# A change to a kernel

A Trainium2 kernel in Tile for eight cores. Each change is traced through the code before it is run; then its result is given, and at the end why.

## The inputs

From the reference program:

~~~python
D_MODEL = 1024
BATCH = 1
SEQ = 2048
DEPTH = 1
CHUNK = 64
HEAD_DIM = 64
ROPE_THETA = 10000.0
EPS = 1e-6
NEG = -1e30
MIX_W = D_MODEL
SWA_WIDTH = MIX_W // 2
SWA_Q_HEADS = SWA_WIDTH // HEAD_DIM
SWA_KV_HEADS = 2
SWA_GROUP = SWA_Q_HEADS // SWA_KV_HEADS
SWA_WINDOW = 128
SWA_WIN_CHUNKS = SWA_WINDOW // CHUNK
DIFF_WIDTH = MIX_W - SWA_WIDTH
DIFF_V_DIM = 2 * HEAD_DIM
DIFF_HEADS = DIFF_WIDTH // DIFF_V_DIM
Q_BLOCK = 128
D_FF = -(-8 * D_MODEL // (3 * 256)) * 256
IN_WIDTHS = [SWA_Q_HEADS * HEAD_DIM, SWA_KV_HEADS * HEAD_DIM, SWA_KV_HEADS * HEAD_DIM,
             DIFF_HEADS * 2 * HEAD_DIM, DIFF_HEADS * 2 * HEAD_DIM, DIFF_HEADS * DIFF_V_DIM]
IN_W = sum(IN_WIDTHS)
IN_SPLITS = [int(v) for v in np.cumsum(IN_WIDTHS)[:-1]]
kernel_name = "hybrid_swa_sink_diff_attn_block"
_drawn_inputs = setup_float32
def setup_float32(seed: int = 0) -> dict:
    key = jax.random.key(0)
    ks = jax.random.split(key, 16)
    nrm = lambda k, shape, scale: jax.random.normal(k, shape, dtype=jnp.float32) * scale
    gain = lambda k, shape: 1.0 + 0.02 * jax.random.normal(k, shape, dtype=jnp.float32)
    return {
        "x": nrm(ks[0], (BATCH, SEQ, D_MODEL), 1.0),
        "w_in": nrm(ks[1], (DEPTH, D_MODEL, IN_W), D_MODEL ** -0.5),
        "swa_sinks": nrm(ks[2], (DEPTH, SWA_Q_HEADS), 1.0),
        "diff_lambda_q1": nrm(ks[3], (DEPTH, HEAD_DIM), 0.1),
        "diff_lambda_k1": nrm(ks[4], (DEPTH, HEAD_DIM), 0.1),
        "diff_lambda_q2": nrm(ks[5], (DEPTH, HEAD_DIM), 0.1),
        "diff_lambda_k2": nrm(ks[6], (DEPTH, HEAD_DIM), 0.1),
        "diff_subln": gain(ks[7], (DEPTH, DIFF_V_DIM)),
        "w_out": nrm(ks[8], (DEPTH, MIX_W, D_MODEL), MIX_W ** -0.5),
        "norm_mix_pre": gain(ks[9], (DEPTH, D_MODEL)),
        "norm_mix_post": gain(ks[10], (DEPTH, D_MODEL)),
        "norm_ffn_pre": gain(ks[11], (DEPTH, D_MODEL)),
        "norm_ffn_post": gain(ks[12], (DEPTH, D_MODEL)),
        "w_gate": nrm(ks[13], (DEPTH, D_MODEL, D_FF), D_MODEL ** -0.5),
        "w_up": nrm(ks[14], (DEPTH, D_MODEL, D_FF), D_MODEL ** -0.5),
        "w_down": nrm(ks[15], (DEPTH, D_FF, D_MODEL), D_FF ** -0.5),
    }
def setup_float32(seed=0):
    import zlib
    import numpy as np
    out = dict(_drawn_inputs(seed))
    spreads = {}
    factors = {'swa_sinks': 8.0,
     'diff_lambda_q2': 8.0,
     'diff_subln': 3.296,
     'norm_mix_post': 3.53,
     'norm_ffn_pre': 3.402,
     'norm_ffn_post': 5.009}
    for name, (base, spread) in spreads.items():
        noise = np.random.default_rng([zlib.crc32(name.encode()), seed]).standard_normal(out[name].shape)
        drawn = base * np.exp(spread * noise) if base else spread * noise
        out[name] = __import__('jax').numpy.asarray(drawn.astype(out[name].dtype))
    for name, factor in factors.items():
        out[name] = (out[name] * factor).astype(out[name].dtype)
    return out
def setup_inputs():
    return {k: jnp.asarray(v).astype(jnp.bfloat16) for k, v in setup_float32(0).items()}
~~~

## The kernel

This version passes the check below.

~~~python
import math
from contextlib import ExitStack
import numpy as np
import ml_dtypes
import concourse.bass as bass
from concourse import mybir
from concourse.libnrt import PhysicalAddress, get_dma_mask_from_physical, logical_to_physical_core_id
BF = mybir.dt.bfloat16
F32 = mybir.dt.float32
I32 = mybir.dt.int32
AF = mybir.ActivationFunctionType
OP = mybir.AluOpType
AX = mybir.AxisListType
PSUM = bass.MemoryType.PSUM
GROUPS = [list(range(8))]
D = 1024
DFF = 2816
EPS = 1e-6
NEG = -30000.0
BIG = -1.0e30
LOW, HIGH = 1.0e-26, 1.0e26
SCALE = 0.125
LAMBDA_INIT = 0.2
def input_shard_spec():
    return {}
def _tables():
    inv = (1.0 / (10000.0 ** (np.arange(0, 64, 2, dtype=np.float32) / 64))).astype(np.float32)
    ang = np.arange(2048, dtype=np.float32)[:, None] * inv[None, :]
    cos, sin = np.cos(ang), np.sin(ang)
    cosd = np.concatenate([cos, cos, cos, cos], axis=1).T
    sind = np.concatenate([sin, sin, sin, sin], axis=1).T
    rope = np.zeros((8, 128, 2, 4, 64), np.float32)
    mask = np.zeros((8, 128, 2), np.float32)
    for c in range(8):
        for i in range(4):
            own = (8 * i + c) * 64
            rope[c, :, 0, i] = cosd[:, own:own + 64]
            rope[c, :, 1, i] = sind[:, own:own + 64]
        mask[c, :, 0] = np.where(np.arange(128) // 16 <= c, 1.0, 0.0)
        if c == 0:
            mask[c, :64, 1] = NEG
    ident = np.eye(128, dtype=np.float32)
    perm = np.zeros((128, 128), np.float32)
    for b in (0, 64):
        for d in range(32):
            perm[b + d + 32, b + d] = -1.0
            perm[b + d, b + d + 32] = 1.0
    edge = np.zeros((8, 128, 68), np.float32)
    for c in range(8):
        for tq in range(2):
            e = edge[c, :, 32 * tq:32 * tq + 32].reshape(128, 4, 8)
            e[:64, 2 * tq, c + 1:] = BIG
            e[:64, 2 * tq + 1:] = BIG
            e[64:, 2 * tq + 1, c + 1:] = BIG
            e[64:, 2 * tq + 2:] = BIG
    edge[0, :, 64] = BIG
    const = np.stack([ident, perm], axis=1)
    bf = ml_dtypes.bfloat16
    return rope.reshape(8, 128, 512).astype(bf), mask, const.astype(bf), edge
def kernel(tc, ins, outs):
    nc = tc.nc
    out = outs[0][0]
    x = ins["x"][0]
    w_in = ins["w_in"][0].rearrange("(k p) n -> p k n", p=128)
    w_out = ins["w_out"][0]
    w_gate = ins["w_gate"][0].rearrange("(k p) n -> p k n", p=128)
    w_up = ins["w_up"][0].rearrange("(k p) n -> p k n", p=128)
    w_down = ins["w_down"][0].rearrange("(f p) n -> p f n", p=128)
    rope_np, mask_np, const_np, edge_np = _tables()
    rope_d = nc.inline_tensor(rope_np, name="rope_tab")
    mask_d = nc.inline_tensor(mask_np, name="mask_tab")
    edge_d = nc.inline_tensor(edge_np, name="edge_tab")
    const_d = nc.inline_tensor(const_np, name="const_tab")
    pid_act = nc.scalar.partition_id()
    pid_pl = nc.gpsimd.partition_id()
    with ExitStack() as st:
        pool = lambda name, bufs=1, **kw: st.enter_context(tc.tile_pool(name=name, bufs=bufs, **kw))
        per = pool("per")
        wpool = pool("w")
        slots = [wpool.tile([128, 4096], BF, name=f"w{n}") for n in range(11)]
        turn_w = [0]
        psx = pool("psx", 2, space=PSUM)
        psy = pool("psy", 2, space=PSUM)
        psb = pool("psb", 2, space=PSUM)
        small = pool("small", 4)
        turn = [0]
        def bank(name="ps", which=None):
            if which is None:
                turn[0] ^= 1
                which = turn[0]
            return (psx if which == 0 else psy).tile([128, 512], F32, tag="xy"[which], name=name)
        def wtile(shape):
            size = int(np.prod(shape[1:]))
            names = "abcd"[:len(shape) - 1]
            flat = slots[turn_w[0] % len(slots)][:, 0:size]
            turn_w[0] += 1
            return flat.rearrange(f"p ({' '.join(names)}) -> p {' '.join(names)}",
                                  **dict(zip(names, shape[1:])))
        const = per.tile([128, 2, 128], BF, name="const")
        ident, perm = const[:, 0, :], const[:, 1, :]
        x_own = per.tile([128, 2, D], BF, name="x_own")
        kall = per.tile([128, 8, 1024], BF, name="kall")
        vall = per.tile([128, 8, 2 * 516], BF, name="vall")
        mask = per.tile([128, 2], F32, name="mask")
        gains = per.tile([128, 17], F32, name="gains")
        gpost = per.tile([128, 2, D], BF, name="gpost")
        lam = per.tile([128, 2], F32, name="lam")
        esink = per.tile([128, 4], F32, name="esink")
        sums = per.tile([128, 32], F32, name="sums")
        odT = per.tile([128, 4, 256], BF, name="odT")
        oaT = per.tile([128, 4, 256], BF, name="oaT")
        pnr = pool("pnr", 1)
        st_p1 = ExitStack()
        atp = pool("atp")
        p1 = st_p1.enter_context(tc.tile_pool(name="p1", bufs=1))
        p1r = st_p1.enter_context(tc.tile_pool(name="p1r", bufs=3))
        rope = p1.tile([128, 2, 4, 64], BF, name="rope")
        raw_g = p1.tile([8, 128], BF, name="raw_g")
        raw_g2 = p1.tile([9, 128], BF, name="raw_g2")
        w_kd = wtile([128, 8, 512])
        nc.sync.dma_start(out=w_kd[:, :, 0:256], in_=w_in[:, :, 1280:1536])
        pid_sp = nc.sync.partition_id()
        for t in range(2):
            for i2 in range(2):
                eng, pid = ((nc.sync, pid_sp), (nc.scalar, pid_act))[i2]
                eng.dma_start(
                    out=x_own[64 * i2:64 * i2 + 64, t, :],
                    in_=x[bass.ds(pid * 64 + (2 * t + i2) * 512, 64), :])
        nc.gpsimd.dma_start(out=const[:], in_=const_d[:, :, :])
        nc.gpsimd.dma_start(out=raw_g[0:8, :], in_=ins["norm_mix_pre"][0].rearrange("(k p) -> k p", p=128))
        nc.gpsimd.dma_start(out=raw_g2[0:8, :], in_=ins["norm_ffn_pre"][0].rearrange("(k p) -> k p", p=128))
        nc.gpsimd.dma_start(out=raw_g2[8:9, :], in_=ins["diff_subln"][0:1, :])
        nc.gpsimd.dma_start(out=mask[:], in_=mask_d[bass.ds(pid_pl, 1), :, :].rearrange("o p n -> (o p) n"))
        def load_w(tile_ap, src):
            return nc.sync.dma_start(out=tile_ap, in_=src)
        load_w(w_kd[:, :, 256:512], w_in[:, :, 1536:1792])
        nc.sync.dma_start(out=rope[:].rearrange("p a i r -> p (a i r)"),
                          in_=rope_d[bass.ds(pid_sp, 1), :, :].rearrange("o p n -> (o p) n"))
        w_vd = wtile([128, 8, 512])
        for b in range(2):
            load_w(w_vd[:, 4 * b:4 * b + 4], w_in[:, 4 * b:4 * b + 4, 1792:2304])
        w_kva = wtile([128, 8, 256])
        load_w(w_kva[:], w_in[:, :, 512:768])
        w_qd = wtile([128, 8, 512])
        for b in range(2):
            load_w(w_qd[:, :, b * 256:b * 256 + 256], w_in[:, :, 768 + b * 256:1024 + b * 256])
        w_qa = wtile([128, 8, 512])
        load_w(w_qa[:], w_in[:, :, 0:512])
        lamv = p1.tile([128, 4, 64], BF, name="lamv")
        sink = p1.tile([128, 8], BF, name="sink")
        load_w(sink[:], ins["swa_sinks"][0:1, :].to_broadcast([128, 8]))
        for n, key in enumerate(["diff_lambda_q1", "diff_lambda_k1", "diff_lambda_q2", "diff_lambda_k2"]):
            load_w(lamv[:, n, :], ins[key][0:1, :].to_broadcast([128, 64]))
        kloc = atp.tile([128, 16, 4, 16], BF, name="kloc")
        vloc = atp.tile([128, 2, 4, 129], BF, name="vloc")
        qbd = atp.tile([128, 4, 2, 256], BF, name="qbd")
        qabd = atp.tile([128, 2, 4, 256], BF, name="qabd")
        kvx = atp.tile([128, 2, 4, 2, 64], BF, name="kvx")
        hT = atp.tile([128, 8, 256], BF, name="hT")
        kva_loc = hT[:, 0:2, :]
        x1 = atp.tile([128, 2, D], F32, name="x1")
        kva_all = x1[:].rearrange("p a n -> p (a n)").bitcast(BF).rearrange("p (r m) -> p r m", r=8)
        kax = kvx[:, 0]
        va = atp.tile([128, 4, 2, 65], BF, name="va")
        ptw = [atp.tile([128, 2, 4, 128], BF, name=f"ptw{n}") for n in range(3)]
        ptd = [atp.tile([128, 4, 4, 128], BF, name=f"ptd{n}") for n in range(2)]
        ones = atp.tile([128, 128], F32, name="ones")
        wz = p1.tile([128, 512], BF, name="wz")
        nc.vector.memset(wz[:], 0.0)
        nc.vector.memset(ones[:], 1.0)
        nc.vector.memset(vloc[:, :, :, 128:129], 1.0)
        nc.vector.memset(va[:, :, :, 64:65], 1.0)
        nc.vector.memset(qbd[:], 0.0)
        nc.vector.memset(qabd[:], 0.0)
        mhalf = atp.tile([128, 2], F32, name="mhalf")
        nc.vector.memset(mhalf[:], -0.5)
        def rstd_of(ss, n, plus=None):
            w = ss.shape[1]
            ms = small.tile([128, w], F32, tag="ms", name="ms")
            if plus is None:
                nc.vector.tensor_scalar(out=ms[:], in0=ss, scalar1=1.0 / n, scalar2=EPS, op0=OP.mult, op1=OP.add)
            else:
                tc.keep_in_program_order(nc.vector.scalar_tensor_tensor(
                    out=ms[:], in0=ss, scalar=1.0 / n, in1=plus, op0=OP.mult, op1=OP.add))
            y = small.tile([128, w], F32, tag="rs", name="rs")
            nc.gpsimd.tensor_tensor(out=y[:], in0=ms[:], in1=mhalf[:, 0:w], op=OP.pow)
            return y
        def rstd_halves(ss):
            part = small.tile([128, 1], F32, tag="part", name="part")
            nc.vector.tensor_scalar(out=part[:], in0=ss[:, 0:1], scalar1=1.0 / D, scalar2=EPS, op0=OP.mult, op1=OP.add)
            return rstd_of(ss[:, 1:2], D, plus=part[:])
        warm = psb.tile([128, 1024], F32, tag="b", name="warm")
        for n in range(8):
            nc.tensor.matmul(warm[:, 0:512], lhsT=wz[:, 0:128], rhs=wz[:], start=True, stop=True)
        def load_gains(raw, lo, n):
            gps_bf = bank("gps")[:].bitcast(BF)
            nc.tensor.transpose(gps_bf[:, 0:n], raw[:], ident[0:n, 0:n])
            nc.vector.tensor_copy(gains[:, lo:lo + n], gps_bf[:, 0:n])
        load_gains(raw_g, 0, 8)
        xo = p1.tile([128, 8, 256], BF, name="xo")
        scale_b = p1.tile([128, 256], F32, name="scale_b")
        rs_rows = {}
        sq_rows = {}
        def row_sq(xt, key, t):
            if t == 0:
                sq_rows[key] = small.tile([128, 2], F32, tag="ssx", name="ssx")
            junk = p1.tile([128, D], BF, tag="junk", name="junk")
            tc.keep_in_program_order(
                nc.scalar.activation(junk[:], xt[:, t, :], AF.Square, accum_out=sq_rows[key][:, t:t + 1]))
        def row_scale(xt, key):
            ss = sq_rows[key]
            r = rstd_of(ss[:], D)
            keep = p1.tile([128, 2], F32, name=f"keep{key}")
            nc.vector.tensor_copy(keep[:], r[:])
            dg = p1.tile([128, 2, 128], F32, name=f"diag{key}")
            for t in range(2):
                nc.vector.tensor_scalar(out=dg[:, t, :], in0=ident, scalar1=keep[:, t:t + 1], scalar2=None, op0=OP.mult)
            rs_rows[key] = keep
            return dg
        def scale_rope(dg):
            rb = bank("rb")
            for t in range(2):
                nc.tensor.matmul(rb[:, t * 128:(t + 1) * 128], lhsT=ones[:], rhs=dg[:, t, :], start=True, stop=True)
            nc.vector.tensor_tensor(
                out=rope[:], in0=rope[:],
                in1=rb[:, 0:256].rearrange("p (i r) -> p i r", i=4).unsqueeze(1).to_broadcast([128, 2, 4, 64]), op=OP.mult)
            nc.scalar.copy(scale_b[:], rb[:, 0:256])
        def transpose_x(xt, t):
            tp = bank("tp")
            tpb = tp[:].bitcast(BF).rearrange("p (k n) -> p k n", k=8)
            for k in range(8):
                nc.tensor.transpose(tpb[:, k, :], xt[:, t, k * 128:(k + 1) * 128], ident)
            return tpb
        KS = 6
        for t in range(2):
            tpb = transpose_x(x_own, t)
            nc.vector.tensor_tensor(
                out=xo[:, 0:KS, t * 128:(t + 1) * 128], in0=tpb[:, 0:KS],
                in1=gains[:, 0:KS].unsqueeze(2).to_broadcast([128, KS, 128]), op=OP.mult)
            if t == 0:
                row_sq(x_own, "o", 0)
            for k in range(KS, 8):
                tc.keep_in_program_order(
                    nc.scalar.activation(xo[:, k, t * 128:(t + 1) * 128], tpb[:, k], AF.Copy, scale=gains[:, k:k + 1]))
        row_sq(x_own, "o", 1)
        dg_own = row_scale(x_own, "o")
        for tl in ptd:
            tc.keep_in_program_order(nc.gpsimd.memset(tl[:, :, :, 0:64], 0.0))
        cos2 = rope[:, 0].unsqueeze(1).to_broadcast([128, 2, 4, 64])
        sin2 = rope[:, 1].unsqueeze(1).to_broadcast([128, 2, 4, 64])
        def rope_start(ps):
            w = ps.shape[1]
            qb = p1r.tile([128, 512], BF, tag="qb", name="qb")[:, 0:w]
            nc.scalar.copy(qb, ps)
            return qb
        def rope_end(qb, cosv, sinv, dims, write):
            w = qb.shape[1]
            rot = bank("rot")[:, 0:w]
            nc.tensor.matmul(rot, lhsT=perm, rhs=qb, start=True, stop=True)
            t1 = p1r.tile([128, 512], BF, tag="t1", name="t1")[:, 0:w]
            t2 = p1r.tile([128, 512], BF, tag="t2", name="t2")[:, 0:w]
            v = lambda ap: ap.rearrange(dims[0], **dims[1])
            nc.vector.tensor_tensor(out=v(t1), in0=v(qb), in1=cosv, op=OP.mult)
            nc.vector.tensor_tensor(out=v(t2), in0=v(rot), in1=sinv, op=OP.mult)
            write(t1, t2)
        own_dims = ("p (b i r) -> p b i r", dict(b=2, i=4))
        def proj_T(w, b):
            ps = bank("pq")
            for j in range(2):
                h = 2 * b + j
                for k in range(8):
                    nc.tensor.matmul(ps[:, j * 256:(j + 1) * 256], lhsT=w[:, k, h * 128:(h + 1) * 128],
                                     rhs=xo[:, k, :], start=(k == 0), stop=(k == 7))
            return rope_start(ps[:])
        def wr_kd(b):
            def wr(t1, t2):
                nc.vector.tensor_tensor(out=kloc[:, :, 2 * b:2 * b + 2, :].rearrange("p j h t -> p h t j"),
                                        in0=t1.rearrange("p (h t j) -> p h t j", h=2, t=16),
                                        in1=t2.rearrange("p (h t j) -> p h t j", h=2, t=16), op=OP.add)
            return wr
        def wr_q(dst, b):
            def wr(t1, t2):
                for e in range(2):
                    sl = slice(64 * e, 64 * e + 64)
                    nc.vector.tensor_tensor(out=dst(b, e),
                                            in0=t1[sl, :].rearrange("p (a n) -> p a n", a=2),
                                            in1=t2[sl, :].rearrange("p (a n) -> p a n", a=2), op=OP.add)
            return wr
        dst_qa = lambda b, e: qabd[64 * b:64 * b + 64, b, e::2, :]
        dst_qd = lambda b, e: qbd[64 * e:64 * e + 64, 2 * b:2 * b + 2, e, :]
        with tc.collective(replica_groups=GROUPS, shared_outs=[kall[:], vall[:], kva_all], sems=3) as cc:
            q0 = proj_T(w_kd, 0)
            scale_rope(dg_own)
            q1 = proj_T(w_kd, 1)
            rope_end(q0, cos2, sin2, own_dims, wr_kd(0))
            pv = [bank("pv", t) for t in range(2)]
            def project_v(b):
                for t in range(2):
                    for k in range(4 * b, 4 * b + 4):
                        nc.tensor.matmul(pv[t][:], lhsT=xo[:, k, t * 128:(t + 1) * 128], rhs=w_vd[:, k, :],
                                         start=(k == 0), stop=(k == 7))
            project_v(0)
            rope_end(q1, cos2, sin2, own_dims, wr_kd(1))
            project_v(1)
            inc = cc.remote_dma_broadcast_einops(
                kall[:], kloc[:].rearrange("p j h t -> p (j h t)"), remote_sem=cc.sems[0],
                repeat="R p m -> S p R m")
            for t in range(2):
                ps = pv[t]
                nc.scalar.activation(vloc[:, t, :, 0:128], ps[:].rearrange("p (h d) -> p h d", h=4), AF.Copy,
                                     scale=rs_rows["o"][:, t:t + 1])
            cc.remote_dma_broadcast_einops(
                vall[:], vloc[:].rearrange("p t h d -> p (t h d)"), remote_sem=cc.sems[1],
                repeat="R (x r) m -> S (R r) x m", sizes={"r": 16})
            ps = bank("pka")
            for s in range(2):
                for k in range(8):
                    nc.tensor.matmul(ps[:, s * 256:s * 256 + 256], lhsT=w_kva[:, k, s * 128:s * 128 + 128],
                                     rhs=xo[:, k, :], start=(k == 0), stop=(k == 7))
            kq = rope_start(ps[:, 0:256])
            nc.vector.tensor_tensor(out=kva_loc[:, 1, :], in0=ps[:, 256:512], in1=scale_b[:], op=OP.mult)
            q0 = proj_T(w_qd, 0)
            def wr_ka(t1, t2):
                nc.vector.tensor_tensor(out=kva_loc[:, 0, :], in0=t1, in1=t2, op=OP.add)
            rope_end(kq, rope[:, 0], rope[:, 1], ("p (i r) -> p i r", dict(i=4)), wr_ka)
            cc.remote_dma_broadcast_einops(
                kva_all, kva_loc.rearrange("p s n -> p (s n)"), remote_sem=cc.sems[2], repeat="R p m -> S p R m")
            sent = cc.last_trigger
            cc.wait_inc(cc.sems[0], inc, acquire=[kall[:]])
            cc.wait_inc(cc.sems[1], inc, acquire=[vall[:]])
            cc.wait_inc(cc.sems[2], inc, acquire=[kva_all])
        kview = kall[:].rearrange("p r (j n) -> p (r j) n", j=16)
        count = {"d": 0, "w": 0}
        def unit_scores(tq, hp, i, qs):
            diag = i == 2 * tq + 1
            w = 64 if diag else 128
            lo = tq * 128 + 128 - w
            sps = psb.tile([128, 1024], F32, tag="b", name="sps")
            for a, q in enumerate(qs):
                for hh in range(2):
                    h = 2 * hp + hh
                    o = (a * 2 + hh) * 2 * w
                    nc.tensor.matmul(sps[:, o:o + 2 * w], lhsT=kview[:, :, h * 16 + i * 4 + q],
                                     rhs=qbd[:, h, :, lo:lo + w], start=True, stop=True)
            if diag:
                pt = ptd[count["d"] % 2]
                count["d"] += 1
                view = pt[:, :, :, 64:128]
                masked = view
            else:
                pt = ptw[count["w"] % 3]
                count["w"] += 1
                view = pt[:]
                masked = pt[:, :, :, 0:64] if i == 2 * tq else None
            nc.scalar.activation(view, sps[:].rearrange("p (a b n) -> p a b n", b=4, n=w), AF.Exp, scale=SCALE)
            if masked is not None:
                nc.vector.tensor_scalar(out=masked, in0=masked, scalar1=3.0e38, scalar2=mask[:, 0:1],
                                        op0=OP.min, op1=OP.mult)
            return pt
        units = []
        for tq in range(2):
            for hp in range(2):
                us = [(tq, hp, i, (2 * z, 2 * z + 1)) for i in range(2 * tq + 1) for z in range(2)]
                us.append((tq, hp, 2 * tq + 1, (0, 1, 2, 3)))
                units += [(u, n == 0, n == len(us) - 1) for n, u in enumerate(us)]
        q1 = proj_T(w_qd, 1)
        rope_end(q0, cos2, sin2, own_dims, wr_q(dst_qd, 0))
        a0 = proj_T(w_qa, 0)
        rope_end(q1, cos2, sin2, own_dims, wr_q(dst_qd, 1))
        ahead = [unit_scores(*units[0][0])]
        a1 = proj_T(w_qa, 1)
        ahead.append(unit_scores(*units[1][0]))
        load_gains(raw_g2, 8, 9)
        nc.vector.tensor_scalar(out=gains[:, 16:17], in0=gains[:, 16:17], scalar1=1.0 - LAMBDA_INIT,
                                scalar2=None, op0=OP.mult)
        rope_end(a0, cos2, sin2, own_dims, wr_q(dst_qa, 0))
        rope_end(a1, cos2, sin2, own_dims, wr_q(dst_qa, 1))
        nc.gpsimd.tensor_copy(kvx[:, :, :, 1, :], kva_loc.rearrange("p s (i r) -> p s i r", i=4))
        halo = nc.s_assert_within(((pid_pl + 7) % 8) * 512 + ((pid_pl + 7) // 8) * 64 - 64, 0, 3584)
        nc.gpsimd.tensor_copy(
            kvx[:, :, :, 0, :],
            kva_all.rearrange("p n m -> p (n m)")[:, bass.ds(halo, 512)].rearrange("p (s i r) -> p s i r", s=2, i=4))
        lprod = p1.tile([128, 2, 64], F32, name="lprod")
        es = p1.tile([128, 2, 2, 2], F32, name="es")
        nc.scalar.activation(es[:].rearrange("p a b c -> p (a b c)"), sink[:], AF.Exp)
        for j2 in range(2):
            sl = slice(64 * j2, 64 * j2 + 64)
            nc.vector.tensor_copy(esink[sl, :].rearrange("p (j e) -> p j e", j=2),
                                  es[sl, :, :, j2].rearrange("p e j -> p j e"))
        pta = [atp.tile([128, 2, 512], BF, name=f"pta{n}") for n in range(2)]
        def swa_scores(n):
            sps = psb.tile([128, 2, 512], F32, tag="b", name="sps")
            for i2 in range(2):
                nc.tensor.matmul(sps[:, i2, :], lhsT=kax[:, 2 * n + i2].rearrange("p b r -> p (b r)"),
                                 rhs=qabd[:].rearrange("p e j (i r) -> p i (e j) r", i=4)[:, 2 * n + i2],
                                 start=True, stop=True)
            if n == 0:
                nc.scalar.activation(pta[n][:, 0, :], sps[:, 0, :], AF.Exp, scale=SCALE, bias=mask[:, 1:2])
                nc.scalar.activation(pta[n][:, 1, :], sps[:, 1, :], AF.Exp, scale=SCALE)
            else:
                nc.scalar.activation(pta[n][:], sps[:], AF.Exp, scale=SCALE)
        def swa_load_v():
            tp = bank("tpv", 0)
            tpb = tp[:].bitcast(BF)
            for i in range(4):
                nc.tensor.transpose(tpb[:, i * 128:(i + 1) * 128], kvx[:, 1, i].rearrange("p b r -> p (b r)"), ident)
            nc.vector.tensor_copy(va[:, :, :, 0:64], tpb[:, 0:512].rearrange("p (i u d) -> p i u d", i=4, u=2))
        lv = lamv[:].rearrange("p (a b) n -> p a b n", b=2)
        nc.vector.tensor_tensor(out=lprod[:], in0=lv[:, :, 0, :], in1=lv[:, :, 1, :], op=OP.mult)
        lsum = p1.tile([128, 2], F32, name="lsum")
        nc.vector.tensor_reduce(out=lsum[:], in_=lprod[:], axis=AX.X, op=OP.add)
        nc.scalar.activation(lsum[:], lsum[:], AF.Exp)
        nc.vector.tensor_tensor(out=lam[:, 0:1], in0=lsum[:, 0:1], in1=lsum[:, 1:2], op=OP.subtract)
        nc.vector.tensor_scalar(out=lam[:, 1:2], in0=lam[:, 0:1], scalar1=-1.0, scalar2=-LAMBDA_INIT,
                                op0=OP.mult, op1=OP.add)
        st_p1.close()
        def after_send(ld):
            tc.add_manual_dep(ld.ins, sent.ins.name,
                              mybir.DependencyInfo(mybir.DependencyClass.Sync, mybir.DependencyReason.DATA),
                              reason="send first")
        for n, key in enumerate(["norm_mix_post", "norm_ffn_post"]):
            after_send(load_w(gpost[:, n, :], ins[key][0:1, :].to_broadcast([128, D])))
        wo_b = wtile([128, 4, 1024])
        after_send(load_w(wo_b[:], w_out[512:1024, :].rearrange("(h p) n -> p h n", p=128)))
        wo_a = wtile([128, 4, 1024])
        for e in range(2):
            after_send(load_w(wo_a[64 * e:64 * e + 64], w_out[256 * e:256 * e + 256, :].rearrange("(j d) n -> d j n", d=64)))
        wgu = []
        def load_gu(f):
            wt = wtile([128, 2, 8, 256])
            for n, w in enumerate((w_gate, w_up)):
                ld = load_w(wt[:, n], w[:, :, f * 256:(f + 1) * 256])
                if f < 9:
                    after_send(ld)
            wgu.append(wt)
        for f in range(9):
            load_gu(f)
        p2 = pool("p2", reuse_waits="tile")
        p2r = pool("p2r", 2, reuse_waits="tile")
        def unit_values(tq, hp, i, qs, pt, acc, first, last):
            for a, q in enumerate(qs):
                for hh in range(2):
                    for m in range(2):
                        nc.tensor.matmul(acc[hh][:, m, 0:129], lhsT=pt[:, a, 2 * hh + m, :],
                                         rhs=vall[:, (i % 2) * 4 + q, :].rearrange(
                                             "p (t h d) -> p t h d", t=2, h=4)[:, i // 2, 2 * hp + hh, :],
                                         start=(first and a == 0 and m == 0), stop=(last and a == len(qs) - 1),
                                         skip_group_check=True)
        def finish_heads(hp, tq, acc):
            od = p2r.tile([128, 2, 128], F32, tag="od", name="od")
            r = small.tile([128, 2, 2], F32, tag="rl", name="rl")
            l = sums[:, 8 * tq + 4 * hp:8 * tq + 4 * hp + 4]
            for hh in range(2):
                nc.vector.tensor_copy(l[:, 2 * hh:2 * hh + 2], acc[hh][:, :, 128])
            nc.vector.reciprocal(r[:].rearrange("p h m -> p (h m)"), l)
            nc.vector.tensor_tensor(out=r[:, :, 1], in0=r[:, :, 1], in1=lam[:, 1:2].to_broadcast([128, 2]), op=OP.mult)
            for hh in range(2):
                a = acc[hh]
                t1 = p2.tile([128, 128], F32, tag="ot", name="ot")
                nc.vector.tensor_scalar(out=t1[:], in0=a[:, 0, 0:128], scalar1=r[:, hh, 0:1], scalar2=None, op0=OP.mult)
                nc.vector.scalar_tensor_tensor(out=od[:, hh, :], in0=a[:, 1, 0:128], scalar=r[:, hh, 1:2], in1=t1[:],
                                               op0=OP.mult, op1=OP.add)
            sq = p2.tile([128, 2, 128], F32, tag="oj", name="oj")
            nc.vector.tensor_tensor(out=sq[:], in0=od[:], in1=od[:], op=OP.mult)
            ss = small.tile([128, 2], F32, tag="ss2", name="ss2")
            nc.vector.tensor_reduce(out=ss[:], in_=sq[:], axis=AX.X, op=OP.add)
            rr = rstd_of(ss[:], 128)
            ob = p2r.tile([128, 2, 128], BF, tag="ob", name="ob")
            for hh in range(2):
                nc.vector.tensor_scalar(out=ob[:, hh, :], in0=od[:, hh, :], scalar1=rr[:, hh:hh + 1], scalar2=None,
                                        op0=OP.mult)
            def evac():
                tp = bank("tpo", 1 - tq)
                tpb = tp[:].bitcast(BF)
                for hh in range(2):
                    nc.tensor.transpose(tpb[:, hh * 128:(hh + 1) * 128], ob[:, hh, :], ident)
                nc.vector.tensor_scalar(
                    out=odT[:, 2 * hp:2 * hp + 2, tq * 128:(tq + 1) * 128],
                    in0=tpb[:, 0:256].rearrange("p (h n) -> p h n", h=2),
                    scalar1=gains[:, 16:17], scalar2=None, op0=OP.mult)
            evac.ob = ob
            return evac
        oa = p2.tile([128, 4, 2, 2, 64], BF, name="oa")
        def swa_finish(i, ov, es, l):
            nc.vector.tensor_tensor(out=l.rearrange("p (j e) -> p j e", j=2), in0=ov[:, :, :, 64],
                                    in1=es[:].rearrange("p (j e) -> p j e", j=2), op=OP.add)
            rl = small.tile([128, 4], F32, tag="la", name="la")
            nc.vector.reciprocal(rl[:], l)
            nc.vector.tensor_tensor(out=oa[:, i], in0=ov[:, :, :, 0:64],
                                    in1=rl[:].rearrange("p (j e) -> p j e", j=2).unsqueeze(3).to_broadcast([128, 2, 2, 64]),
                                    op=OP.mult)
        def swa_transpose(which=1):
            tp = bank("tpa", which)
            tpb = tp[:].bitcast(BF).rearrange("p (i j n) -> p i j n", i=4, j=2)
            for i in range(4):
                for jp in range(2):
                    nc.tensor.transpose(tpb[:, i, jp, :], oa[:, i, jp].rearrange("p e d -> p (e d)"), ident)
            for jp in range(2):
                nc.vector.tensor_copy(
                    oaT[:, 2 * jp:2 * jp + 2, :].rearrange("p j (i r) -> p j i r", i=4),
                    tpb[:, :, jp, :].rearrange("p i (j r) -> p j i r", j=2))
        def swa_values(i):
            ops = bank("ops", 0)
            ov = ops[:, 0:260].rearrange("p (j e d) -> p j e d", j=2, e=2)
            pt = pta[i // 2][:, i % 2, :].rearrange("p (e j r) -> p e j r", e=2, j=4)
            for jp in range(2):
                for e in range(2):
                    nc.tensor.matmul(ov[:, jp, e, :], lhsT=pt[:, e, 2 * jp:2 * jp + 2, :].rearrange("p j r -> p (j r)"),
                                     rhs=va[:, i, e, :], start=(jp == 0 and e == 0), stop=True,
                                     skip_group_check=True)
            swa_finish(i, ov, esink, sums[:, 16 + 4 * i:20 + 4 * i])
        def norm_tail(sts, g, res, dst, after=None, cut=512):
            ss = small.tile([128, 2], F32, tag="ssn", name="ssn")
            tmp = pnr.tile([128, D], F32, tag="tmpn", name="tmpn")
            junk = pnr.tile([128, 512], BF, tag="junkn", name="junkn")
            for n, ps in enumerate(sts):
                nc.scalar.activation(junk[:], ps, AF.Square, accum_out=ss[:, n:n + 1])
                if n == 1:
                    r = rstd_halves(ss)
                tc.keep_in_program_order(nc.vector.tensor_tensor(
                    out=tmp[:, n * 512:(n + 1) * 512], in0=ps, in1=g[:, n * 512:(n + 1) * 512], op=OP.mult))
            for n, sl in enumerate((slice(0, cut), slice(cut, D))):
                nc.vector.scalar_tensor_tensor(out=dst[:, sl], in0=tmp[:, sl], scalar=r[:], in1=res[:, sl],
                                               op0=OP.mult, op1=OP.add)
                if after:
                    after(n)
        def mix_mm(tq, which=None):
            sts = []
            for n in range(2):
                ps = bank("mix", 1 - tq if which is None else which)
                for k in range(8):
                    lt = (oaT if k < 4 else odT)[:, k % 4, tq * 128:(tq + 1) * 128]
                    rt = (wo_a if k < 4 else wo_b)[:, k % 4, n * 512:(n + 1) * 512]
                    nc.tensor.matmul(ps[:], lhsT=lt, rhs=rt, start=(k == 0), stop=(k == 7))
                sts.append(ps[:])
            return sts
        def mix_norm(tq, sts):
            ss = small.tile([128, 2], F32, tag="ssh", name="ssh")
            junk = pnr.tile([128, 512], BF, tag="junkn", name="junkn")
            def sq(n):
                nc.scalar.activation(junk[:], x1[:, tq, n * 512:(n + 1) * 512], AF.Square, accum_out=ss[:, n:n + 1])
            norm_tail(sts, gpost[:, 0, :], x_own[:, tq, :], x1[:, tq, :], after=sq)
            r = rstd_halves(ss)
            hs = kloc[:].rearrange("p j h t -> p (j h t)")
            nc.vector.tensor_scalar(out=hs, in0=x1[:, tq, :], scalar1=r[:], scalar2=None, op0=OP.mult)
            return hs
        def h_transpose(tq, hs):
            tp = bank("tph", 0)
            tpb = tp[:].bitcast(BF).rearrange("p (k n) -> p k n", k=8)
            for k in range(8):
                nc.tensor.transpose(tpb[:, k, :], hs[:, k * 128:(k + 1) * 128], ident)
            nc.vector.tensor_tensor(out=hT[:, :, tq * 128:(tq + 1) * 128], in0=tpb,
                                    in1=gains[:, 8:16].unsqueeze(2).to_broadcast([128, 8, 128]), op=OP.mult)
        state = {}
        for n, (u, fst, lst) in enumerate(units):
            tq, hp = u[0], u[1]
            if n + 2 < len(units):
                ahead.append(unit_scores(*units[n + 2][0]))
            if fst:
                acc = [bank(f"acc{hh}", hp)[:].rearrange("p (m d) -> p m d", m=2) for hh in range(2)]
            unit_values(*u, ahead.pop(0), acc, fst, lst)
            if lst:
                state[tq, hp] = finish_heads(hp, tq, acc)
            if (tq, hp) == (0, 1):
                z = n - 3
                if z < 2:
                    swa_scores(z)
                if z == 0:
                    swa_load_v()
                else:
                    swa_values(2 * z - 2)
                    swa_values(2 * z - 1)
            if (tq, hp) == (1, 0) and u[2:] == (0, (0, 1)):
                swa_transpose()
            if (tq, hp) == (1, 0) and u[2:] == (0, (2, 3)):
                state[0, 0]()
                state[0, 1]()
            if (tq, hp) == (1, 0) and u[2:] == (1, (0, 1)):
                sts0 = mix_mm(0)
                hs0 = mix_norm(0, sts0)
            if (tq, hp) == (1, 1) and u[2:] == (2, (0, 1)):
                state[1, 0]()
        h_transpose(0, hs0)
        p3 = pool("p3", reuse_waits="tile")
        p3r = pool("p3r", 2, reuse_waits="tile")
        actT = p3.tile([128, 22, 256], BF, name="actT")
        def gate_up(f, lo, hi, middle=None):
            w = hi - lo
            ps = psb.tile([128, 2, 2, 256], F32, tag="b", name="gu")
            for s in range(2):
                if middle and s == 1:
                    middle()
                for n in range(2):
                    for k in range(8):
                        nc.tensor.matmul(ps[:, s, n, 0:w], lhsT=wgu[f][:, n, k, s * 128:(s + 1) * 128],
                                         rhs=hT[:, k, lo:hi], start=(k == 0), stop=(k == 7))
            gate_act(f, lo, hi, ps)
        def gate_act(f, lo, hi, ps):
            w = hi - lo
            sg = p3r.tile([128, 2, 256], F32, tag="sg", name="sg")
            nc.scalar.activation(sg[:, :, 0:w], ps[:, :, 0, 0:w], AF.Silu)
            nc.vector.tensor_tensor(out=actT[:, 2 * f:2 * f + 2, lo:hi], in0=sg[:, :, 0:w], in1=ps[:, :, 1, 0:w], op=OP.mult)
        EARLY = 6
        okt = small.tile([128, 32], F32, tag="okt", name="okt")
        nc.vector.tensor_scalar(out=okt[:], in0=sums[:], scalar1=LOW, scalar2=None, op0=OP.is_ge)
        nc.vector.scalar_tensor_tensor(out=okt[:], in0=sums[:], scalar=HIGH, in1=okt[:], op0=OP.is_le, op1=OP.mult)
        ok1 = small.tile([128, 1], F32, tag="ok1", name="ok1")
        nc.vector.tensor_reduce(out=ok1[:], in_=okt[:], axis=AX.X, op=OP.min)
        flag = small.tile([1, 1], I32, tag="flag", name="flag")
        def count():
            cnt = bank("cnt", 1)
            nc.tensor.matmul(cnt[0:1, 0:1], lhsT=ok1[:], rhs=ones[:, 0:1], start=True, stop=True)
            nc.vector.tensor_scalar(out=flag[:], in0=cnt[0:1, 0:1], scalar1=127.5, scalar2=None, op0=OP.is_lt)
        gate_up(0, 0, 128, middle=count)
        bad = nc.values_load(flag[0:1, 0:1], min_val=0, max_val=1)
        def dyn(ap):
            return ap.rearrange("p o n -> p (o n)")
        def safe_swa():
            qt, pn, pT = ptw[0][:, 0, 0, :], ptw[0][:, 0, 1, :], ptw[0][:, 0, 2, :]
            with tc.For_i(0, 4) as i:
                with tc.For_i(0, 2) as e:
                    for jp in range(2):
                        nc.vector.tensor_copy(qt.rearrange("p (j r) -> p j r", j=2),
                                              qabd[:].rearrange("p e j n -> p (e j) n")
                                              [:, bass.ds(4 * e + 2 * jp, 2), bass.ds(64 * i, 64)])
                        sc = psb.tile([128, 1024], F32, tag="b", name="sas")
                        nc.tensor.matmul(sc[:, 0:128], lhsT=qt,
                                         rhs=dyn(kax.rearrange("p i b r -> p i (b r)")[:, bass.ds(i, 1), :]),
                                         start=True, stop=True)
                        nc.vector.tensor_scalar(out=sc[:, 0:64], in0=sc[:, 0:64], scalar1=edges[:, bass.ds(64 + i, 1)],
                                                scalar2=None, op0=OP.add)
                        mx = small.tile([128, 4], F32, tag="mx", name="mx")
                        rs = rsink[:, bass.ds(e + 2 * jp, 1)]
                        nc.vector.tensor_reduce(out=mx[:, 0:1], in_=sc[:, 0:128], axis=AX.X, op=OP.max)
                        nc.vector.scalar_tensor_tensor(out=mx[:, 0:1], in0=mx[:, 0:1], scalar=SCALE, in1=rs,
                                                       op0=OP.mult, op1=OP.max)
                        nc.vector.tensor_scalar(out=mx[:, 1:2], in0=mx[:, 0:1], scalar1=-1.0, scalar2=None, op0=OP.mult)
                        nc.scalar.activation(pn, sc[:, 0:128], AF.Exp, scale=SCALE, bias=mx[:, 1:2])
                        nc.scalar.activation(mx[:, 2:3], rs, AF.Exp, bias=mx[:, 1:2])
                        tp = psb.tile([128, 1024], F32, tag="b", name="tps")
                        tpb = tp[:].bitcast(BF)
                        nc.tensor.transpose(tpb[:, 0:128], pn, ident)
                        nc.vector.tensor_copy(pT, tpb[:, 0:128])
                        ov = bank("opss", 0)
                        nc.tensor.matmul(ov[:, 0:65], lhsT=pT,
                                         rhs=va[:].rearrange("p i e d -> p (i e d)")[:, bass.ds(130 * i + 65 * e, 65)],
                                         start=True, stop=True)
                        nc.vector.tensor_tensor(out=mx[:, 3:4], in0=ov[:, 64:65], in1=mx[:, 2:3], op=OP.add)
                        nc.vector.reciprocal(mx[:, 3:4], mx[:, 3:4])
                        nc.vector.tensor_scalar(
                            out=oa[:].rearrange("p i j e d -> p (i j e d)")[:, bass.ds(256 * i + 64 * e + 128 * jp, 64)],
                            in0=ov[:, 0:64], scalar1=mx[:, 3:4], scalar2=None, op0=OP.mult)
            swa_transpose(0)
        def safe_diff():
            pn, pT = ptw[0][:, 0], ptw[1][:, 0]
            om = p2.tile([128, 2, 128], F32, tag="oj", name="oj")
            buf = x1[:].rearrange("p a n -> p (a n)")
            zero = ptw[1][:, 1, 0, :]
            nc.vector.memset(zero, 0.0)
            with tc.For_i(0, 4) as h:
                with tc.For_i(0, 2) as tq:
                    with tc.For_i(0, 2) as m:
                        sc = [psb.tile([128, 1024], F32, tag="b", name="scs") for _ in range(2)]
                        mx = small.tile([128, 4], F32, tag="mx", name="mx")
                        for i in range(4):
                            nc.tensor.matmul(
                                sc[i // 2][:, (i % 2) * 512:(i % 2) * 512 + 512],
                                lhsT=qbd[:].rearrange("p h m n -> p (h m n)")[:, bass.ds(512 * h + 256 * m + 128 * tq, 128)],
                                rhs=kall[:].rearrange("p r (j n) -> p (r j) n", j=16)[:, :, bass.ds(16 * h + 4 * i, 4)],
                                start=True, stop=True)
                        for z in range(2):
                            edge = sc[z][:].rearrange("p (i r n) -> p (i r) n", i=2, r=8)
                            nc.vector.tensor_tensor(
                                out=buf[:, 1024 * z:1024 * z + 1024].rearrange("p (i n) -> p i n", n=64), in0=edge,
                                in1=edges[:, bass.ds(32 * tq + 16 * z, 16)].unsqueeze(2).to_broadcast([128, 16, 64]),
                                op=OP.add)
                            nc.vector.tensor_reduce(out=mx[:, z:z + 1], in_=buf[:, 1024 * z:1024 * z + 1024], axis=AX.X, op=OP.max)
                        nc.vector.tensor_tensor(out=mx[:, 0:1], in0=mx[:, 0:1], in1=mx[:, 1:2], op=OP.max)
                        nc.vector.tensor_scalar(out=mx[:, 0:1], in0=mx[:, 0:1], scalar1=-SCALE, scalar2=None, op0=OP.mult)
                        acc = bank("accs", 0)
                        nc.tensor.matmul(acc[:, 0:129], lhsT=zero, rhs=const[:].rearrange("p a b -> p (a b)")[:, 0:129],
                                         start=True, stop=False, skip_group_check=True)
                        with tc.For_i(0, 2) as z:
                            for y in range(2):
                                nc.scalar.activation(
                                    pn.rearrange("p q k -> p k q"),
                                    buf[:, bass.ds(1024 * z + 512 * y, 512)].rearrange("p (k q) -> p k q", q=4),
                                    AF.Exp, scale=SCALE, bias=mx[:, 0:1])
                                tp = psb.tile([128, 1024], F32, tag="b", name="tps")
                                tpb = tp[:].bitcast(BF)
                                for q in range(4):
                                    nc.tensor.transpose(tpb[:, q * 128:(q + 1) * 128], pn[:, q, :], ident)
                                nc.vector.tensor_copy(pT.rearrange("p q k -> p (q k)"), tpb[:, 0:512])
                                for q in range(4):
                                    nc.tensor.matmul(acc[:, 0:129], lhsT=pT[:, q, :],
                                                     rhs=vall[:, 4 * y + q, :][:, bass.ds(516 * z + 129 * h, 129)],
                                                     start=False, stop=True, skip_group_check=True)
                        nc.vector.reciprocal(mx[:, 2:3], acc[:, 128:129])
                        nc.vector.tensor_scalar(out=om[:].rearrange("p m d -> p (m d)")[:, bass.ds(128 * m, 128)],
                                                in0=acc[:, 0:128], scalar1=mx[:, 2:3], scalar2=None, op0=OP.mult)
                    nc.vector.scalar_tensor_tensor(out=om[:, 0, :], in0=om[:, 1, :], scalar=lam[:, 1:2], in1=om[:, 0, :],
                                                   op0=OP.mult, op1=OP.add)
                    nc.vector.tensor_tensor(out=om[:, 1, :], in0=om[:, 0, :], in1=om[:, 0, :], op=OP.mult)
                    ss = small.tile([128, 1], F32, tag="sssafe", name="sssafe")
                    nc.vector.tensor_reduce(out=ss[:], in_=om[:, 1, :], axis=AX.X, op=OP.add)
                    rr = rstd_of(ss[:], 128)
                    nc.vector.tensor_scalar(out=pn[:, 0, :], in0=om[:, 0, :], scalar1=rr[:, 0:1], scalar2=None, op0=OP.mult)
                    tp = psb.tile([128, 1024], F32, tag="b", name="tpf")
                    tpb = tp[:].bitcast(BF)
                    nc.tensor.transpose(tpb[:, 0:128], pn[:, 0, :], ident)
                    nc.vector.tensor_scalar(out=odT[:].rearrange("p h n -> p (h n)")[:, bass.ds(256 * h + 128 * tq, 128)],
                                            in0=tpb[:, 0:128], scalar1=gains[:, 16:17], scalar2=None, op0=OP.mult)
        edges = p3.tile([128, 68], F32, name="edges")
        rsink = p3.tile([128, 4], F32, name="rsink")
        sink2 = p3.tile([128, 8], BF, name="sink2")
        def load_rest():
            load_gu(9)
            load_gu(10)
        def load_down(wd):
            f = len(wd)
            nf = 4 if f < 5 else 2
            wt = wtile([128, nf, 1024])
            load_w(wt[:], w_down[:, 4 * f:4 * f + nf, :])
            wd.append(wt)
        def down(tq, sts, wd):
            for n in range(2):
                for f in range(22):
                    nc.tensor.matmul(sts[n], lhsT=actT[:, f, tq * 128:(tq + 1) * 128],
                                     rhs=wd[f // 4][:, f % 4, n * 512:(n + 1) * 512], start=(f == 0), stop=(f == 21))
        obs = [ptw[tq][:].rearrange("p a b n -> p (a b n)") for tq in range(2)]
        dn1 = [bank("dn1", 1)[:] for n in range(2)]
        def finish_down(wd):
            dn0 = [bank("dn0", 0)[:] for n in range(2)]
            down(0, dn0, wd)
            norm_tail(dn0, gpost[:, 1, :], x1[:, 0, :], obs[0])
            down(1, dn1, wd)
        EARLY = 6
        kept = turn_w[0]
        with tc.If(bad == 0, preferred_fallthrough_block=True) as choice:
            gate_up(1, 0, 128)
            state[1, 1]()
            hs1 = mix_norm(1, mix_mm(1))
            load_rest()
            for f in range(2, EARLY):
                if f == EARLY - 1:
                    h_transpose(1, hs1)
                gate_up(f, 0, 128)
            wd = []
            for f in range(11):
                gate_up(f, 128 if f < EARLY else 0, 256)
                if f < 6:
                    load_down(wd)
            finish_down(wd)
        del wgu[9:]
        turn_w[0] = kept
        with choice.Else():
            nc.gpsimd.dma_start(out=edges[:], in_=edge_d[bass.ds(pid_pl, 1), :, :].rearrange("o p n -> (o p) n"))
            nc.gpsimd.dma_start(out=sink2[:], in_=ins["swa_sinks"][0:1, :].to_broadcast([128, 8]))
            for j2 in range(2):
                sl = slice(64 * j2, 64 * j2 + 64)
                nc.vector.tensor_copy(rsink[sl, :].rearrange("p (j e) -> p j e", j=2),
                                      sink2[sl, :].rearrange("p (e j z) -> p e j z", e=2, j=2)[:, :, :, j2]
                                      .rearrange("p e j -> p j e"))
            safe_swa()
            safe_diff()
            for tq in range(2):
                h_transpose(tq, mix_norm(tq, mix_mm(tq, 0)))
            load_rest()
            wd = []
            for f in range(11):
                gate_up(f, 0, 256)
                if f < 6:
                    load_down(wd)
            finish_down(wd)
        def to_rank0(cc, pieces):
            for arm in tc.SwitchCoreId([mybir.EngineType.Pool]):
                rank = arm.logical % 8
                if rank == 0:
                    cc.wait_entry_barrier(synchronizes=[])
                phys = logical_to_physical_core_id(arm.logical - rank, arm.node_id_4)
                dst = PhysicalAddress.from_phys(phys, node_id=arm.node_id_4)
                for sem, recv, src in pieces:
                    if rank == 0:
                        cc.wait_inc(cc.sems[sem], 80, acquire=[recv[:, 1:8]])
                    else:
                        cc.remote_dma(recv[:, rank], src, remote_sem=cc.sems[sem], pid=dst.pnc, routing_id=dst.rid,
                                      dma_engine_mask=get_dma_mask_from_physical(int(arm) % 128, phys))
        CUT = 512
        halves = [slice(0, CUT), slice(CUT, D)]
        ov = out.rearrange("(i n r) d -> i r n d", n=8, r=64)
        with tc.collective(replica_groups=GROUPS, shared_outs=[kall[:], vall[:]], sems=3) as cc:
            for tq in range(2):
                ob = obs[tq]
                if tq == 0:
                    to_rank0(cc, [(0, kall[:], ob)])
                else:
                    norm_tail(dn1, gpost[:, 1, :], x1[:, tq, :], ob, cut=CUT)
                    to_rank0(cc, [(1 + n, vall[:, :, cs], ob[:, cs]) for n, cs in enumerate(halves)])
                cols = [slice(0, 1024)] if tq == 0 else halves
                for m, cs in enumerate(cols):
                    whole = kall if tq == 0 else vall
                    for i2 in range(2):
                        nc.scalar.dma_start(out=ov[2 * tq + i2, :, 0, cs], in_=ob[64 * i2:64 * i2 + 64, cs])
                    for i2 in range(2):
                        nc.sync.dma_start(out=ov[2 * tq + i2, :, 1:8, cs], in_=whole[64 * i2:64 * i2 + 64, 1:8, cs])
~~~

## The check

Each version is built for the chip and then run in the instruction-level simulator with its race detector on. The run must end, and the outputs must be finite and agree with the reference within bounds. A version can fail by a data race, a semaphore race, a deadlock, NaN or inf, wrong values, a read of memory that it has not written, or a refusal by the build. The simulator fills memory that was never written with NaN and refuses most reads of bytes that still belong to an earlier tile. Tile gives a tile its slot at its first write; tiles of one tag take their slots in the order in which the code first writes them, while other ready work may be reordered; a deadlock over slots is found when the kernel is built.

## Change 1, to the kernel above

~~~diff
--- before.py
+++ after.py
@@ -163,7 +163,7 @@
         kax = kvx[:, 0]
         va = atp.tile([128, 4, 2, 65], BF, name="va")
         ptw = [atp.tile([128, 2, 4, 128], BF, name=f"ptw{n}") for n in range(3)]
-        ptd = [atp.tile([128, 4, 4, 128], BF, name=f"ptd{n}") for n in range(2)]
+        ptd = [atp.tile([128, 2, 8, 128], BF, name=f"ptd{n}") for n in range(2)]
         ones = atp.tile([128, 128], F32, name="ones")
         wz = p1.tile([128, 512], BF, name="wz")
         nc.vector.memset(wz[:], 0.0)
@@ -339,9 +339,11 @@
             for a, q in enumerate(qs):
                 for hh in range(2):
                     h = 2 * hp + hh
-                    o = (a * 2 + hh) * 2 * w
-                    nc.tensor.matmul(sps[:, o:o + 2 * w], lhsT=kview[:, :, h * 16 + i * 4 + q],
-                                     rhs=qbd[:, h, :, lo:lo + w], start=True, stop=True)
+                    for m in range(2):
+                        o = 512 * m + (a * 2 + hh) * w
+                        sl = slice(64 * m, 64 * m + 64)
+                        nc.tensor.matmul(sps[:, o:o + w], lhsT=kview[sl, :, h * 16 + i * 4 + q],
+                                         rhs=qbd[sl, h, m, lo:lo + w], start=True, stop=True)
             if diag:
                 pt = ptd[count["d"] % 2]
                 count["d"] += 1
@@ -352,7 +354,7 @@
                 count["w"] += 1
                 view = pt[:]
                 masked = pt[:, :, :, 0:64] if i == 2 * tq else None
-            nc.scalar.activation(view, sps[:].rearrange("p (a b n) -> p a b n", b=4, n=w), AF.Exp, scale=SCALE)
+            nc.scalar.activation(view, sps[:].rearrange("p (a b n) -> p a b n", a=2, n=w), AF.Exp, scale=SCALE)
             if masked is not None:
                 nc.vector.tensor_scalar(out=masked, in0=masked, scalar1=3.0e38, scalar2=mask[:, 0:1],
                                         op0=OP.min, op1=OP.mult)
@@ -441,7 +443,7 @@
             for a, q in enumerate(qs):
                 for hh in range(2):
                     for m in range(2):
-                        nc.tensor.matmul(acc[hh][:, m, 0:129], lhsT=pt[:, a, 2 * hh + m, :],
+                        nc.tensor.matmul(acc[hh][:, m, 0:129], lhsT=pt[:, m, 2 * a + hh, :],
                                          rhs=vall[:, (i % 2) * 4 + q, :].rearrange(
                                              "p (t h d) -> p t h d", t=2, h=4)[:, i // 2, 2 * hp + hh, :],
                                          start=(first and a == 0 and m == 0), stop=(last and a == len(qs) - 1),
~~~

### Trace

1. Hunks in order.
   - Hunk 1: `ptd` goes from `[128, 4, 4, 128]` to `[128, 2, 8, 128]` BF, two tiles in `atp`.
   - Hunk 2: each score matmul in `unit_scores` becomes two, on partitions `64*m` to `64*m+63` of `kview` and `qbd`, with output offset `512*m + (a*2+hh)*w` in `sps` (pool `psb`, tag "b").
   - Hunk 3: the `Exp` reads `sps` with `a=2` in place of `b=4`.
   - Hunk 4: `unit_values` takes `pt[:, m, 2 * a + hh, :]` in place of `pt[:, a, 2 * hh + m, :]`.
   - No semaphore, tag or DMA is altered.

2. Hunk 1, space and other users. 4·4·128 = 2048 elements and 2·8·128 = 2048 elements, so each tile stays at 4096 bytes per partition. The early memset is `tl[:, :, :, 0:64]`; on the new shape it zeroes 2·8 rows of 64, again the lower half of all 16 rows. The upper halves come from `view = pt[:, :, :, 64:128]` before use. No later line indexes `ptd`; `safe_swa`, `safe_diff` and `obs` use `ptw`, whose shape is unchanged. This closes.

3. Hunk 2, do the two K=64 products equal the old K=128 products? `dst_qd` is `qbd[64 * e:64 * e + 64, 2 * b:2 * b + 2, e, :]`, and the whole tile is first zeroed by `nc.vector.memset(qbd[:], 0.0)`. Column group m is therefore nonzero only on partitions 64m to 64m+63. The old matmul over 128 rows added zeros from the other half. The new one reads `qbd[sl, h, m, lo:lo + w]` and `kview[sl, ...]` with the same `sl`, so it sums the same nonzero terms. Query columns are `lo:lo+w`, as before.

4. Offsets by hand.
   - Wide unit (tq=0, hp=0, i=0, qs=(0,1)), w=128. Trip a=0, hh=0: m=0 writes 0:128 and m=1 writes 512:640. Middle trip a=0, hh=1: 128:256 and 640:768. Last trip a=1, hh=1: 384:512 and 896:1024.
   - Diagonal unit, w=64, four q. First trip: 0:64 and 512:576. Middle trip a=2, hh=0: 256:320 and 768:832. Last trip a=3, hh=1, index 7: 448:512 and 960:1024.
   - Each column of 0:1024 is written exactly once and no output crosses column 512. The `Exp` meets no unwritten column.

5. Operand legality. `lhsT` is 64 partitions by 128 columns at a step of 64 elements, the same free step as before; `rhs` is 64 by w. Both start at partition 0 or 64, and output starts at partition 0. The Trainium skill's TensorE page allows tile positions at 0/32/64/96 matching the operands' start partitions, so row tiles 0 and 64 are permitted. Both operands are BF and the output is F32 in PSUM, at most 128 columns.

6. Do two row tiles meet in one PSUM bank? The Trainium skill's PSUM page says different row tiles cannot access one bank at the same time, and that a collision can go wrong silently at small widths. `sps` is `[128, 1024]` F32, 4096 bytes, which is two whole 2 KiB banks. Row tile 0 (m=0) writes only columns 0:512, the first bank; row tile 64 (m=1) writes only 512:1024, the second. Consecutive matmuls alternate tile and bank together, in the wide and diagonal cases alike. Had the old `(a, hh, m)` column order been kept, both row tiles would have shared a bank; the `512 * m` term closes the suspicion.

7. Can an earlier or later tenant of the same slot supply the collision? `psb` has two slots.
   - Between units, the new writes to a slot must follow the prior tenant's `Exp` read, which itself follows every matmul of that tenant; m=1 writes cannot be in flight then.
   - `swa_scores` and `gate_up` write with K=128, after the slot's previous reader.
   - `warm` has no reader. It takes the first slot and writes only 0:512. With two slots, unit 0 takes the other and unit 1 follows `warm`. Before unit 0's scores, its `qbd` data has gone through PE projections issued after `warm`, then ACT and DVE. MATMULs also start and complete in program order by the TensorE page, so `warm` has finished. This closes.

8. Accumulate bits. Every score matmul has `start=True, stop=True`. A start clears bits over its bank and written quadrants but leaves data. No later score matmul accumulates onto an earlier column, and each bank's sequence is separate. Data in 0:128 survives the start at 128:256. No partial group remains open in either bank.

9. Is `qbd` complete for the first scores? `ahead = [unit_scores(*units[0][0])]` follows `rope_end(q0, ..., wr_q(dst_qd, 0))`, which writes h=0,1 for both e. Units 0 and 1 have hp=0 and read exactly h=0,1. Units with hp=1 need h=2,3, written by `wr_q(dst_qd, 1)` after `a0 = proj_T(w_qa, 0)`, before the loop issues hp=1. The new half-partition reads lie inside these writes. `kall` is acquired by `cc.wait_inc(cc.sems[0], inc, acquire=[kall[:]])` before any unit.

10. Hunk 3. For w=128, 1024 = 2·4·128, so the input is `[128, 2, 4, 128]`, matching `ptw`. For w=64, 1024 = 2·8·64, matching `ptd`'s `[128, 2, 8, 64]` view. Index a of the rearrangement is m, and b is 2·(old a)+hh, precisely the written order. One activation still reads two banks, after the matmuls into both.
   - Mask: on wide units with i == 2*tq, `pt[:, :, :, 0:64]` is `[128, 2, 4, 64]`; on diagonals the whole view is masked. The mask depends only on key partition through `mask[:, 0:1]`, so permuting row groups leaves its meaning intact.

11. Hunk 4. `pt[:, m, 2 * a + hh, :]`: first trip a=0, hh=0, m=0 gives row (0,0), written from columns 0:w. Middle trip a=1, hh=0, m=1 gives (1,2), from 512+2w onward, matching `o = 512 + (1*2+0)*w`. Last diagonal trip a=3, hh=1, m=1 gives (1,7), the eighth of eight rows. For wide units the top index is 3 of 4. The right-hand `vall` slice, destination `acc[hh][:, m, 0:129]`, loop order and start condition are untouched. Thus m=0 starts the bank and m=1 finds clear bits there, as before. Diagonal `pt` lower halves are the zeros of step 2.

12. Does the larger matmul count create a cycle? A unit now issues 8 or 16 score matmuls, but still one `sps`, one `Exp` and one `pt`. Tag-"b" first-write order is unaltered, and the reuse distances of `ptw` (3) and `ptd` (2) are the same. No new slot wait appears.

13. Weighing. No fault was found in indices, shapes, initialization or ordering. The riskiest new access is the pair of row tiles writing PSUM concurrently, and `o = 512 * m + (a * 2 + hh) * w` keeps them in separate banks of a two-bank tile. The remaining risk is an unprinted builder rule on 64-row operands. The forecast is that this version passes.

Verdict before the run: it passes the check (chance of passing: 92 in 100).

### Result

The version passed the check.

## Why change 1 passed

A near version failed with a data race:

~~~text
concourse.bass_interp.WorkerRaceCondition: Worker process crashed during simulation: 1 (exit code 1), 2 (exit code 1), 3 (exit code 1), 4 (exit code 1), 8 (exit code 1)
[cut]
~~~

From that version to this one:

~~~diff
--- before.py
+++ after.py
@@ -164,5 +164,5 @@
         va = atp.tile([128, 4, 2, 65], BF, name="va")
         ptw = [atp.tile([128, 2, 4, 128], BF, name=f"ptw{n}") for n in range(3)]
-        ptd = [atp.tile([128, 4, 4, 128], BF, name=f"ptd{n}") for n in range(2)]
+        ptd = [atp.tile([128, 2, 8, 128], BF, name=f"ptd{n}") for n in range(2)]
         ones = atp.tile([128, 128], F32, name="ones")
         wz = p1.tile([128, 512], BF, name="wz")
@@ -340,8 +340,8 @@
                 for hh in range(2):
                     h = 2 * hp + hh
-                    o = (a * 2 + hh) * 2 * w
                     for m in range(2):
+                        o = 512 * m + (a * 2 + hh) * w
                         sl = slice(64 * m, 64 * m + 64)
-                        nc.tensor.matmul(sps[:, o + w * m:o + w * m + w], lhsT=kview[sl, :, h * 16 + i * 4 + q],
+                        nc.tensor.matmul(sps[:, o:o + w], lhsT=kview[sl, :, h * 16 + i * 4 + q],
                                          rhs=qbd[sl, h, m, lo:lo + w], start=True, stop=True)
             if diag:
@@ -355,5 +355,5 @@
                 view = pt[:]
                 masked = pt[:, :, :, 0:64] if i == 2 * tq else None
-            nc.scalar.activation(view, sps[:].rearrange("p (a b n) -> p a b n", b=4, n=w), AF.Exp, scale=SCALE)
+            nc.scalar.activation(view, sps[:].rearrange("p (a b n) -> p a b n", a=2, n=w), AF.Exp, scale=SCALE)
             if masked is not None:
                 nc.vector.tensor_scalar(out=masked, in0=masked, scalar1=3.0e38, scalar2=mask[:, 0:1],
@@ -444,5 +444,5 @@
                 for hh in range(2):
                     for m in range(2):
-                        nc.tensor.matmul(acc[hh][:, m, 0:129], lhsT=pt[:, a, 2 * hh + m, :],
+                        nc.tensor.matmul(acc[hh][:, m, 0:129], lhsT=pt[:, m, 2 * a + hh, :],
                                          rhs=vall[:, (i % 2) * 4 + q, :].rearrange(
                                              "p (t h d) -> p t h d", t=2, h=4)[:, i // 2, 2 * hp + hh, :],
~~~

The change splits each K=128 score matmul into two K=64 matmuls, on partitions 0–63 and 64–127, so `unit_scores` now uses two row tiles. The Trainium skill's PSUM page decides the case: different row tiles may not access one PSUM bank at the same time, and software must keep them apart. Queue order between two TensorE instructions is not enough across row tiles of one tiling mode that write one bank and quadrant.

The line that keeps the version right is `o = 512 * m + (a * 2 + hh) * w`. The `sps` tile is two 2 KiB banks of 512 F32 columns. Row tile m=0 writes only 0:512 and m=1 only 512:1024, for w=128 and w=64 alike.

The near version also split by `sl`, but wrote `sps[:, o + w * m:o + w * m + w]` with `o = (a * 2 + hh) * 2 * w`. In a wide unit, a=0 and hh=0 puts m=0 at 0:128 and m=1 at 128:256: one bank, both row tiles, back to back. Its run ended in `WorkerRaceCondition`. The printed part of the message names no pair, and this is only the first of several such pairs; but the two versions differ only in the column order, with `pt` laid out consistently in each, so the shared bank is the fault that the difference removes.

The `a=2` rearrangement for `Exp` and `pt[:, m, 2 * a + hh, :]` follow the new column order, so the values stay the same.

The trace in hindsight. Step 6 decided it: it named the two row tiles, the bank rule and the `512 * m` term, and said that the old column order would put both tiles in one bank. The near version's race agrees with that.

Step 2 holds one false statement: "No later line indexes `ptd`". `unit_scores` does, in `pt = ptd[count["d"] % 2]`; its view and its reader were covered by steps 10 and 11, so the finding stands.

Step 13 left open "an unprinted builder rule on 64-row operands", a guess; the result settles that the build accepts these operands. Behaviour on a chip is not run.

To carry over. When a matmul is split by contraction rows into row tiles at different start partitions, check that the row tiles' outputs lie in different PSUM banks, even where their columns are disjoint.
